# A change to a kernel

A Trainium2 kernel in raw Bass. Each change is traced through the code before it is run; then its result is given, and at the end why.

## The inputs

From the reference program:

~~~python
D_MODEL = 1024
BATCH = 1
SEQ = 512
DEPTH = 2
CHUNK = 64
N_MIXERS = 2
EPS = 1e-6
A_HEADS = 16
A_HEAD_DIM = 64
A_KV_HEADS = 2
A_GROUP = A_HEADS // A_KV_HEADS
A_WINDOW = 128
A_WINDOW_CHUNKS = A_WINDOW // CHUNK
ROPE_THETA = 500000.0
ROPE_DIM = A_HEAD_DIM // 4
A_Q_COLS = A_HEADS * A_HEAD_DIM
A_KV_COLS = A_KV_HEADS * A_HEAD_DIM
A_IN_COLS = A_Q_COLS + 2 * A_KV_COLS
R_HEADS = 4
R_QK_DIM = D_MODEL // R_HEADS
R_V_DIM = 2 * D_MODEL // R_HEADS
R_ROT_BASE = 10000.0
R_QK_COLS = R_HEADS * R_QK_DIM
R_V_COLS = R_HEADS * R_V_DIM
R_IN_COLS = 2 * R_QK_COLS + 2 * R_V_COLS
D_FF = 2816
CONV_WIDTH = 3
N_A_LAYERS = (DEPTH + 1) // 2
N_B_LAYERS = DEPTH // 2
kernel_name = "hybrid_swa_sink_retention_convffn"
_drawn_inputs = setup_inputs
def setup_inputs(seed: int = 0) -> dict:
    key = jax.random.key(seed)
    ks = jax.random.split(key, 14)
    f32 = jnp.float32
    def w(k, shape, fan_in):
        return jax.random.normal(k, shape, f32) * (fan_in ** -0.5)
    return {
        "x": jax.random.normal(ks[0], (BATCH, SEQ, D_MODEL), f32),
        "norm1_g": 1.0 + 0.02 * jax.random.normal(ks[1], (DEPTH, D_MODEL), f32),
        "norm2_g": 1.0 + 0.02 * jax.random.normal(ks[2], (DEPTH, D_MODEL), f32),
        "attn_w_qkv": w(ks[3], (N_A_LAYERS, D_MODEL, A_IN_COLS), D_MODEL),
        "attn_w_o": w(ks[4], (N_A_LAYERS, A_Q_COLS, D_MODEL), A_Q_COLS),
        "attn_q_gain": 1.0 + 0.02 * jax.random.normal(ks[5], (N_A_LAYERS, A_HEAD_DIM), f32),
        "attn_k_gain": 1.0 + 0.02 * jax.random.normal(ks[6], (N_A_LAYERS, A_HEAD_DIM), f32),
        "attn_sinks": 0.5 * jax.random.normal(ks[7], (N_A_LAYERS, A_HEADS), f32),
        "ret_w_in": w(ks[8], (N_B_LAYERS, D_MODEL, R_IN_COLS), D_MODEL),
        "ret_w_o": w(ks[9], (N_B_LAYERS, R_V_COLS, D_MODEL), R_V_COLS),
        "ffn_w_up": w(ks[10], (DEPTH, D_MODEL, 2 * D_FF), D_MODEL),
        "ffn_conv_w": w(ks[11], (DEPTH, CONV_WIDTH, 1, 2 * D_FF), CONV_WIDTH),
        "ffn_conv_b": 0.01 * jax.random.normal(ks[12], (DEPTH, 2 * D_FF), f32),
        "ffn_w_down": w(ks[13], (DEPTH, D_FF, D_MODEL), D_FF),
    }
def setup_inputs(seed=0):
    import zlib
    import numpy as np
    out = dict(_drawn_inputs(seed))
    spreads = {}
    factors = {'attn_q_gain': 8.0,
     'attn_k_gain': 8.0,
     'attn_sinks': 8.0,
     'ffn_conv_b': 4.667,
     'norm2_g': 2.923}
    for name, (base, spread) in spreads.items():
        noise = np.random.default_rng([zlib.crc32(name.encode()), seed]).standard_normal(out[name].shape)
        drawn = base * np.exp(spread * noise) if base else spread * noise
        out[name] = __import__('jax').numpy.asarray(drawn.astype(out[name].dtype))
    for name, factor in factors.items():
        out[name] = (out[name] * factor).astype(out[name].dtype)
    return out
~~~

## The kernel

This version passes the check below. Parts that the changes do not touch are left out, as marked.

~~~python
from contextlib import ExitStack
import numpy as np
import concourse.bass as bass
from concourse import mybir
F32 = mybir.dt.float32
F32R = mybir.dt.float32r
ALU = mybir.AluOpType
ACT = mybir.ActivationFunctionType
AX = mybir.AxisListType
P = 128
D = 1024
S = 512
KT = D // P
PT = S // P
EPS = 1e-6
CHUNK = 64
NCH = S // CHUNK
A_DH, A_KVH = 64, 2
A_ROT = A_DH // 4
A_SCALE = A_DH ** -0.5
ROPE_THETA = 500000.0
R_HEADS = 4
R_QK = D // R_HEADS
R_V = 2 * D // R_HEADS
R_BASE = 10000.0
RV_T = R_V // P
D_FF = 2816
FT = D_FF // P
KH = FT // 2
UW = 2048
DW = KH * P
KVC = 256
KV_ACT = 3
WARM_COLS = 256
WARM_MMS = 6
PAIR_KV = 0
PAIR_Q = 1
PAIR_WO = 3
PAIR_UP = (5, 40)
PAIR_DN = (5 + FT // 2, 40 + FT // 2)
PAIR_RET = PAIR_DN[0] + KT
assert PAIR_RET == 24 and PAIR_RET + 4 * R_HEADS == PAIR_UP[1]
C_DMAS = 6
NORM_A, NORM_F0, NORM_R, NORM_F1 = range(4)
SQ_BASE = (0, KT, 2 * KT, 3 * KT + R_HEADS * RV_T)
SQ_HEAD = 3 * KT
XE_WH, XE_WO, XE_DN0 = 0, KT, 2 * KT
XE_RO = 3 * KT
XE_DN1 = 3 * KT + R_HEADS * KT
TD_QKV = 0
TD_WO = 9
TD_UP0 = TD_WO + 12
TD_RO = TD_UP0 + FT
TD_UP1 = TD_RO + 6 * R_HEADS
ST_A, ST_F0, ST_R, ST_HEAD, ST_F1 = 0, 1, 2, 3, 3 + R_HEADS
BC_F0, BC_R, BC_HEAD, BC_F1 = 0, 1, 2, 2 + R_HEADS
def trunk(nc, xT, w_kv, w_q, w_ao, w_up0, w_dn0, w_ret, w_up1, w_dn1, gains, conv, gain_col, gain_rot, sinks,
          ident_d, rot_a, rot_r, decay, out):
    ctx = ExitStack()
    with ctx:
        def sb(name, shape, dt=F32, scope=ctx):
            return scope.enter_context(nc.sbuf_tensor(name, shape, dt))
        def sem(name):
            return ctx.enter_context(nc.semaphore(name))
# ... lines 65 to 79 left out
        rcol = sb("rcol", [P, 2, PT])
        rbc = sb("rbc", [P, 2, S])
        ps = ctx.enter_context(nc.psum_tensor("ps", [P, 8, S], F32))
# ... lines 83 to 155 left out
        w_hi_ok, w_lo_ok, w_used = sem("w_hi_ok"), sem("w_lo_ok"), sem("w_used")
        tile_done = sem("tile_done")
        h_hi_ok, h_ready = sem("h_hi_ok"), sem("h_ready")
        sq_ok, ssum_ok = sem("sq_ok"), sem("ssum_ok")
        col_done, var_ok, r_ok, bc_done, bc_ok = (sem(n) for n in ("col_done", "var_ok", "r_ok", "bc_done", "bc_ok"))
        xe_ok = sem("xe_ok")
        v_ok, ve_ok = sem("v_ok"), sem("ve_ok")
        evar_ok = sem("evar_ok")
        ksq_ok, kss_ok, kvar_ok, ks_ok, kn_ok, krot_ok = (sem(n) for n in (
# ... lines 165 to 184 left out
        def q_bank(n):
            return (4, 6, 5, 7)[n] if n < PT else 6 + n % 2
        def q_sums(eng, n):
            if n % PT < PT - 1:
                eng.wait_ge(tile_done, TD_QKV + 3 * (n // PT + 1) + n % PT + 1)
            else:
                eng.wait_ge(w_used, 2 * (n // PT + 2))
        def w_sums(eng, h, m):
            if m % 4 < 3:
                eng.wait_ge(tile_done, TD_WO + 3 * (2 * h + m // 4) + m % 4 + 1)
            else:
                eng.wait_ge(w_used, 2 * (PAIR_WO + h) + m // 4 + 1)
        def w_bank(h, m):
            return m % 4 if h else 6 + m % 2
        def score_bank(g, par):
            return 2 * (g % 2) + par
        KT_BANK, TT_BANK, PV_BANK = 2, 4, 5
        GROUPS = [(g // NCH, g % NCH) for g in range(A_KVH * NCH)]
        def kv_cols(k):
            return 1, slice(k * KVC, (k + 1) * KVC)
# ... lines 205 to 215 left out
        def _(sp):
            def load(src, pair, s, cols):
                sp.wait_ge(w_lo_ok, 2 * pair + s - 1)
                sp.dma_start(raw[:, s, 0:cols], src).then_inc(w_loaded[s], 16)
            for k in range(KT):
# ... lines 221 to 223 left out
                if k + 1 >= KV_ACT:
                    kv_load(sp, k + 1)
            sp.dma_start(raw[:, 0, 0:UW // 2], w_q[0][:, 0:UW // 2]).then_inc(q_in, 16)
            sp.dma_start(raw[:, 0, UW // 2:UW], w_q[0][:, UW // 2:UW]).then_inc(w_loaded[0], 16 * (PAIR_Q + 1))
            load(w_q[1], PAIR_Q, 1, UW)
            for s in range(2):
                load(w_q[2 + s], PAIR_Q + 1, s, UW)
            for j in range(2):
                for s in range(2):
                    load(w_ao[2 * j + s], PAIR_WO + j, s, UW)
            def rows(src, i):
                return src[bass.ds(i, 1), :, :].rearrange("o p f -> (o p) f")
            def mlp(layer, w_up, w_dn):
                with sp.Fori(0, FT // 2) as j:
                    for s in range(2):
                        load(rows(w_up, 2 * j + s), PAIR_UP[layer] + j, s, UW)
                with sp.Fori(0, KT) as j:
                    for s in range(2):
                        load(rows(w_dn, 2 * j + s), PAIR_DN[layer] + j, s, DW)
            mlp(0, w_up0, w_dn0)
            with sp.Fori(0, 4 * R_HEADS) as j:
                for s in range(2):
                    load(rows(w_ret, 2 * j + s), PAIR_RET + j, s, UW)
            mlp(1, w_up1, w_dn1)
            for m in range(KT):
                sp.wait_ge(xe_ok, XE_DN1 + m + 1)
                sp.dma_start(out[m], x[:, m, :]).then_inc(o_out, 16)
            sp.wait_ge(o_out, 16 * KT)
        @block.scalar
        def _(act):
            act.dma_start(gain[:, :, :], gains).then_inc(g_in, 16)
            for k in range(1, KV_ACT):
                kv_load(act, k)
            def split(pair, s, cols):
                act.wait_ge(w_loaded[s], 16 * (pair + 1))
                act.wait_ge(w_used, 2 * pair + s - 1)
                nc.scalar.activation(w_hi[:, s, 0:cols], raw[:, s, 0:cols], ACT.Copy).then_inc(w_hi_ok, 1)
            def hi_part(norm, m):
                nc.scalar.activation(h_hi[:, m, :], x[:, m, :], ACT.Copy,
                                     scale=gain[:, norm, m:m + 1]).then_inc(h_hi_ok, 1)
            def hi_tile(norm, m):
                hi_part(norm, m)
                square(SQ_BASE[norm], m, x[:, m, :])
            def square(base, m, src):
                n = base + m
                if not (isinstance(n, int) and n < 2):
                    act.wait_ge(ssum_ok, n - 1)
                nc.scalar.activation(sq[:, m % 2, :], src, ACT.Square).then_inc(sq_ok, 1)
            def broadcast_out(n, which, bank=7):
                act.wait_ge(bc_done, n + 1)
                nc.scalar.activation(rbc[:, which, :], ps[:, bank, :], ACT.Copy).then_inc(bc_ok, 1)
            act.wait_ge(warm_ok, 1)
            nc.scalar.activation(warm[:, :], warm[:, :], ACT.Copy)
# ... lines 277 to 292 left out
            def x_square(k):
                nc.scalar.activation(xsq[:, k, :], x[:, k, :], ACT.Square).then_inc(sq_ok, 1)
# ... lines 295 to 411 left out
            def mlp(layer, last_layer):
                up, dn = PAIR_UP[layer], PAIR_DN[layer]
                def up_pair(j, s, cols, first=False):
                    i = 2 * j + s
                    f = FT * layer + i
                    if first and s == 0:
                        broadcast_out(BC_F1 if layer else BC_F0, 0)
                    for ab in range(2):
                        act.wait_ge(u_ok, 2 * f + ab + 1)
                        c = cvec[:, layer, bass.ds(i, 1), 4 * ab + 2:4 * ab + 4].rearrange("p o f -> p (o f)")
                        nc.scalar.activation(y[:, ab, :], u[:, ab, 2:S + 2], ACT.Identity,
                                             scale=c[:, 0:1], bias=c[:, 1:2]).then_inc(yb_ok, 1)
                    split(up + j + 1, s, cols)
                    act.wait_ge(y_ok, 2 * f + 1)
                    nc.scalar.activation(y[:, 0, :], y[:, 0, :], ACT.Gelu).then_inc(ge_ok, 1)
                    act.wait_ge(gp_ok, f + 1)
                    nc.scalar.activation(g_hi[:, bass.ds(i, 1), :].rearrange("p o f -> p (o f)"), gp[:, :],
                                         ACT.Copy).then_inc(ghi_ok, 1)
                for s in range(2):
                    up_pair(0, s, UW, first=True)
                with act.Fori(1, FT // 2 - 1) as j:
                    for s in range(2):
                        up_pair(j, s, UW)
                for s in range(2):
                    up_pair(FT // 2 - 1, s, DW)
                def down(m, e, cols):
                    if cols:
                        split(dn + m + 1, 0, cols)
                    if not last_layer:
                        act.wait_ge(ssum_ok, SQ_BASE[NORM_R] + m - 1)
                        act.wait_ge(xe_ok, XE_DN0 + m + 1)
                        gv = gain[:, NORM_R, bass.ds(m, 1)]
                        nc.scalar.activation(h_hi[:, bass.ds(m, 1), :].rearrange("p o f -> p (o f)"),
                                             x[:, bass.ds(m, 1), :].rearrange("p o f -> p (o f)"), ACT.Copy,
                                             scale=gv).then_inc(h_hi_ok, 1)
                        nc.scalar.activation(sq[:, e, :], x[:, bass.ds(m, 1), :].rearrange("p o f -> p (o f)"),
                                             ACT.Square).then_inc(sq_ok, 1)
                    if cols:
                        split(dn + m + 1, 1, cols)
                with act.Fori(0, KT // 2 - 1) as j:
                    for e in range(2):
                        down(2 * j + e, e, DW)
                down(KT - 2, 0, DW)
                down(KT - 1, 1, 0 if last_layer else UW)
            mlp(0, False)
            def qkvg(h, first):
                p0 = PAIR_RET if first else PAIR_RET + 4 * h - 1
                pv = PAIR_RET + 1 if first else p0 + 2
                split(p0 + 1, 0, UW)
                rotated(h, 0)
                split(p0 + 1, 1, UW)
                rotated(h, 1)
                if not first:
                    for s in range(2):
                        split(p0 + 2, s, UW)
                split(pv + 1, 0, UW)
                act.wait_ge(w_used, 2 * pv + 2)
                for t in range(PT):
                    nc.scalar.activation(v_hi[:, t, :], ps[:, 4 + t, :], ACT.Copy,
                                         scale=rcol[:, 0, t:t + 1]).then_inc(vhi_ok, 1)
                split(pv + 1, 1, UW)
                for t in range(PT):
                    w = S - t * P
                    act.wait_ge(pf_ok, 4 * h + t + 1)
                    nc.scalar.activation(p_hi[:, t, 0:w], pf[:, t % 2, 0:w], ACT.Copy).then_inc(phi_ok, 1)
                for m in range(2):
                    gate(h, m)
                split(pv + 2, 0, UW)
                for m in range(RV_T):
                    act.wait_ge(o_done, 4 * h + m + 1)
                    square(SQ_HEAD + 4 * h, m, ps[:, m, :])
                gate(h, 2)
                broadcast_out(BC_HEAD + h, 1, bank=5)
                for m in range(2):
                    out_hi(h, m)
                gate(h, 3)
                for m in range(2, RV_T):
                    out_hi(h, m)
                split(pv + 2, 1, UW)
            def gate(h, m):
                act.wait_ge(gx_ok, 4 * h + m + 1)
                nc.scalar.activation(sg[:, m, :], sg[:, m, :], ACT.Silu).then_inc(sg_ok, 1)
            def out_hi(h, m):
                act.wait_ge(ot_ok, 4 * h + m + 1)
                nc.scalar.activation(o_hi[:, m, :], sg[:, m, :], ACT.Copy).then_inc(ohi_ok, 1)
            def rotated(h, s):
                for i in range(2):
                    act.wait_ge(rot_ok, 4 * h + 2 * s + i + 1)
                    nc.scalar.activation(qk_hi[:, 2 * s + i, :], rt[:, 2 * i, :], ACT.Copy).then_inc(qhi_ok, 1)
            act.wait_ge(w_used, 2 * PAIR_RET)
            act.dma_start(tab, rot_r).then_inc(r_in, 16)
            act.dma_start(dec[:, :, :], decay).then_inc(r_in, 16)
            broadcast_out(BC_R, 0)
            qkvg(0, True)
            with act.Fori(1, R_HEADS) as h:
                qkvg(h, False)
            for m in range(KT):
                act.wait_ge(xe_ok, XE_RO + KT * (R_HEADS - 1) + m + 1)
                hi_part(NORM_F1, m)
                square(SQ_BASE[NORM_F1], m, x[:, m, :])
# ... lines 512 to 516 left out
        def _(dve):
            def split(pair, s, cols):
                dve.wait_ge(w_hi_ok, 2 * pair + s + 1)
                nc.vector.tensor_tensor(w_lo[:, s, 0:cols], raw[:, s, 0:cols], w_hi[:, s, 0:cols].bitcast(F32),
                                        ALU.subtract).then_inc(w_lo_ok, 1)
            def lo_tile(norm, m, xm, hm, lm, g):
                dve.wait_ge(h_hi_ok, KT * norm + m + 1)
                nc.vector.scalar_tensor_tensor(lm, xm, g, hm.bitcast(F32), ALU.mult,
                                               ALU.subtract).then_inc(h_ready, 1)
            def lo_static(norm, m):
                lo_tile(norm, m, x[:, m, :], h_hi[:, m, :], h_lo[:, m, :], gain[:, norm, m:m + 1])
            def variance(n, which, width, bank=6):
                dve.wait_ge(col_done, n + 1)
                nc.vector.tensor_scalar(var[:, which, :], ps[:, bank, 0:PT], 1.0 / width, EPS, ALU.mult,
                                        ALU.add).then_inc(var_ok, 1)
            def add_tile(m, bank):
                nc.vector.tensor_tensor(x[:, m, :], ps[:, bank, :], x[:, m, :], ALU.add).then_inc(xe_ok, 1)
# ... lines 534 to 557 left out
            def x_variance():
                variance(ST_A, 0, D, bank=5)
                dve.wait_ge(var_ok, ST_A + 1)
                nc.vector.tensor_scalar(evar[:, :], var[:, 0, :], EPS, None, ALU.mult).then_inc(evar_ok, 1)
# ... lines 562 to 628 left out
            def add_half(h, m):
                w_sums(dve, h, m)
                add_tile(m, w_bank(h, m))
# ... lines 632 to 736 left out
            def mlp(layer, last_layer):
                up, dn = PAIR_UP[layer], PAIR_DN[layer]
                td = (TD_UP0, TD_UP1)[layer]
                def up_pair(j, s, cols, first=False):
                    i = 2 * j + s
                    f = FT * layer + i
                    c = cvec[:, layer, bass.ds(i, 1), :].rearrange("p o f -> p (o f)")
                    if first and s == 0:
                        variance(ST_F1 if layer else ST_F0, 0, D)
                        dve.wait_ge(cst, 4 + layer)
                        dve.wait_ge(bc_ok, (BC_F1 if layer else BC_F0) + 1)
                    dve.wait_ge(tile_done, td + i + 1)
                    nc.vector.tensor_tensor(u[:, 0, 2:S + 2], ps[:, 2 * s, :], rbc[:, 0, :], ALU.mult).then_inc(u_ok, 1)
                    dve.wait_ge(w_used, 2 * (up + j) + s + 1)
                    nc.vector.tensor_tensor(u[:, 1, 2:S + 2], ps[:, 2 * s + 1, :], rbc[:, 0, :],
                                            ALU.mult).then_inc(u_ok, 1)
                    for ab in range(2):
                        dve.wait_ge(yb_ok, 2 * f + ab + 1)
                        nc.vector.scalar_tensor_tensor(y[:, ab, :], u[:, ab, 1:S + 1], c[:, 4 * ab + 1:4 * ab + 2],
                                                       y[:, ab, :], ALU.mult, ALU.add).then_inc(y1_ok, 1)
                    for ab in range(2):
                        dve.wait_ge(y1_ok, 2 * f + ab + 1)
                        nc.vector.scalar_tensor_tensor(y[:, ab, :], u[:, ab, 0:S], c[:, 4 * ab:4 * ab + 1],
                                                       y[:, ab, :], ALU.mult, ALU.add).then_inc(y_ok, 1)
                    split(up + j + 1, s, cols)
                    dve.wait_ge(ge_ok, f + 1)
                    dve.wait_ge(y_ok, 2 * f + 2)
                    nc.vector.tensor_tensor(gp[:, :], y[:, 0, :], y[:, 1, :], ALU.mult).then_inc(gp_ok, 1)
                    dve.wait_ge(ghi_ok, f + 1)
                    gi = (slice(None), bass.ds(i, 1), slice(None))
                    nc.vector.tensor_tensor(g_lo[gi].rearrange("p o f -> p (o f)"), gp[:, :],
                                            g_hi[gi].rearrange("p o f -> p (o f)").bitcast(F32),
                                            ALU.subtract).then_inc(glo_ok, 1)
                for s in range(2):
                    up_pair(0, s, UW, first=True)
                with dve.Fori(1, FT // 2 - 1) as j:
                    for s in range(2):
                        up_pair(j, s, UW)
                for s in range(2):
                    up_pair(FT // 2 - 1, s, DW)
                def down(m, e, cols):
                    if cols:
                        split(dn + m + 1, 0, cols)
                    dve.wait_ge(w_used, 2 * (dn + m) + 2)
                    xm = x[:, bass.ds(m, 1), :].rearrange("p o f -> p (o f)")
                    nc.vector.tensor_tensor(xm, ps[:, 4 + e, :], xm, ALU.add).then_inc(xe_ok, 1)
                    if not last_layer:
                        lo_tile(NORM_R, m, xm, h_hi[:, bass.ds(m, 1), :].rearrange("p o f -> p (o f)"),
                                h_lo[:, bass.ds(m, 1), :].rearrange("p o f -> p (o f)"),
                                gain[:, NORM_R, bass.ds(m, 1)])
                    if cols:
                        split(dn + m + 1, 1, cols)
                with dve.Fori(0, KT // 2 - 1) as j:
                    for e in range(2):
                        down(2 * j + e, e, DW)
                down(KT - 2, 0, DW)
                down(KT - 1, 1, 0 if last_layer else UW)
            mlp(0, False)
            def rotary(p, s, h, first=False):
                dve.wait_ge(w_used, 2 * p + s + 1)
                if first:
                    dve.wait_ge(csr_ok, 2)
                if s == 1:
                    dve.wait_ge(qlo_ok, 4 * h + 2)
                a, b = ps[:, 4 + 2 * s, :], ps[:, 5 + 2 * s, :]
                nc.vector.tensor_tensor(rt[:, 0, :], a, csr[:, 0, :], ALU.mult)
                nc.vector.tensor_tensor(rt[:, 1, :], b, csr[:, 1, :], ALU.mult).then_inc(rt_ok, 1)
                nc.vector.tensor_tensor(rt[:, 2, :], b, csr[:, 0, :], ALU.mult)
                nc.vector.tensor_tensor(rt[:, 3, :], a, csr[:, 1, :], ALU.mult).then_inc(rt_ok, 1)
            def rotated_lo(h, s):
                for i in range(2):
                    n = 2 * s + i
                    dve.wait_ge(qhi_ok, 4 * h + n + 1)
                    nc.vector.tensor_tensor(qk_lo[:, n, :], rt[:, 2 * i, :], qk_hi[:, n, :].bitcast(F32),
                                            ALU.subtract).then_inc(qlo_ok, 1)
            def qkvg(h, first):
                p0 = PAIR_RET if first else PAIR_RET + 4 * h - 1
                pv = PAIR_RET + 1 if first else p0 + 2
                rotary(p0, 0, h, first)
# ... lines 816 to 832 left out
                def p_lo_part(t):
                    dve.wait_ge(phi_ok, 4 * h + t + 1)
                    nc.vector.tensor_tensor(p_lo[:, t, 0:S - t * P], pf[:, t % 2, 0:S - t * P],
                                            p_hi[:, t, 0:S - t * P].bitcast(F32), ALU.subtract).then_inc(plo_ok, 1)
# ... lines 837 to 846 left out
                def gate_in(m):
                    nc.vector.tensor_tensor(sg[:, m, :], ps[:, 4 + m, :], rbc[:, 0, :], ALU.mult).then_inc(gx_ok, 1)
                def normalised(m):
                    dve.wait_ge(sq_ok, SQ_HEAD + 4 * h + m + 1)
                    nc.vector.tensor_tensor(rt[:, m, :], ps[:, m, :], rbc[:, 1, :], ALU.mult).then_inc(on_ok, 1)
                def gated(m):
                    dve.wait_ge(sg_ok, 4 * h + m + 1)
                    dve.wait_ge(on_ok, 4 * h + m + 1)
                    nc.vector.tensor_tensor(sg[:, m, :], rt[:, m, :], sg[:, m, :], ALU.mult).then_inc(ot_ok, 1)
                def o_lo_part(m):
                    dve.wait_ge(ohi_ok, 4 * h + m + 1)
                    nc.vector.tensor_tensor(o_lo[:, m, :], sg[:, m, :], o_hi[:, m, :].bitcast(F32),
                                            ALU.subtract).then_inc(olo_ok, 1)
                dve.wait_ge(w_used, 2 * (pv + 1) + 1)
                for m in range(2):
                    gate_in(m)
                split(pv + 2, 0, UW)
                variance(ST_HEAD + h, 1, R_V, bank=4)
                dve.wait_ge(g_done, h + 1)
                gate_in(2)
                dve.wait_ge(bc_ok, BC_HEAD + h + 1)
                for m in range(2):
                    normalised(m)
                    gated(m)
                o_lo_part(0)
                dve.wait_ge(w_used, 2 * (pv + 1) + 2)
                gate_in(3)
                o_lo_part(1)
                normalised(2)
                gated(2)
                normalised(3)
                gated(3)
                o_lo_part(2)
                o_lo_part(3)
                split(pv + 2, 1, UW)
            def add_head(h, s, e, p):
                if e < 3:
                    dve.wait_ge(tile_done, TD_RO + 6 * h + 3 * s + e + 1)
                else:
                    dve.wait_ge(w_used, 2 * p + s + 1)
                add_tile(4 * s + e, e)
            def add_square(base, m):
# ... lines 889 to 894 left out
            dve.wait_ge(r_in, 32)
            variance(ST_R, 0, D)
            qkvg(0, True)
            with dve.Fori(1, R_HEADS) as h:
                qkvg(h, False)
            for m in range(KT):
                add_head(R_HEADS - 1, m // 4, m % 4, PAIR_UP[1] - 1)
                if m >= 1:
                    lo_static(NORM_F1, m - 1)
# ... lines 904 to 912 left out
        def _(pool):
            steps = [0]
            def step(ins):
                steps[0] += 1
                ins.then_inc(pool_step, 1)
                pool.wait_ge(pool_step, steps[0])
# ... lines 919 to 938 left out
            def add_squares(base, tiles):
                for m in range(tiles):
                    add_square(base, m)
            def inv_root(n, which):
                pool.wait_ge(var_ok, n + 1)
                nc.gpsimd.tensor_tensor(rcol[:, which, :], var[:, which, :], mhalf[:, 0:PT],
                                        ALU.pow).then_inc(r_ok, 1)
# ... lines 946 to 970 left out
            def q_root(n):
                pool.wait_ge(qvar_ok, n + 1)
                nc.gpsimd.tensor_tensor(qs[:, n % 2, :], qvar[:, n % 2, :], mhalf[:, 0:8], ALU.pow).then_inc(qs_ok, 1)
# ... lines 974 to 1038 left out
            add_squares(SQ_BASE[NORM_F0], KT)
            pool.wait_ge(w_used, 2 * PAIR_UP[0])
            nc.gpsimd.memset(u[:, :, 0:2], 0.0).then_inc(cst, 1)
            inv_root(ST_F0, 0)
            add_squares(SQ_BASE[NORM_R], KT)
            inv_root(ST_R, 0)
            pool.wait_ge(r_in, 32)
            pool.wait_ge(bc_ok, BC_R + 1)
            for i in range(2):
                nc.gpsimd.tensor_tensor(csr[:, i, :], tab[:, i, :], rbc[:, 0, :], ALU.mult).then_inc(csr_ok, 1)
            def qkvg(h, first):
                for s in range(2):
                    for i, op in ((0, ALU.subtract), (1, ALU.add)):
                        pool.wait_ge(rt_ok, 4 * h + 2 * s + i + 1)
                        nc.gpsimd.tensor_tensor(rt[:, 2 * i, :], rt[:, 2 * i, :], rt[:, 2 * i + 1, :],
                                                op).then_inc(rot_ok, 1)
                add_squares(SQ_HEAD + 4 * h, RV_T)
                inv_root(ST_HEAD + h, 1)
# ... lines 1057 to 1063 left out
        def _(pe):
            def mm3(dst, st, mv, start, stop):
                nc.tensor.matmul(dst, st[0], mv[0], start=start, stop=False)
                nc.tensor.matmul(dst, st[0], mv[1], start=False, stop=False)
                return nc.tensor.matmul(dst, st[1], mv[0], start=False, stop=stop)
            def weights(s, c0, c1):
                return w_hi[:, s, c0:c1], w_lo[:, s, c0:c1]
            def hidden(k, c0=0, c1=S):
                return h_hi[:, k, c0:c1], h_lo[:, k, c0:c1]
            def unit(pair, s):
                pe.wait_ge(w_lo_ok, 2 * pair + s + 1)
            def columns(n, squares, bank=6):
                pe.wait_ge(ssum_ok, squares)
                for t in range(PT):
                    last = nc.tensor.matmul(ps[:, bank, t:t + 1], ssum[:, t * P:(t + 1) * P], ones[:, :],
                                            start=True, stop=True)
                last.then_inc(col_done, 1)
            def broadcast(n, which, bank=7):
                pe.wait_ge(r_ok, n + 1)
                for t in range(PT):
                    last = nc.tensor.matmul(ps[:, bank, t * P:(t + 1) * P],
                                            rcol[:, which, t:t + 1].to_broadcast([P, P]), ident[:, :],
                                            start=True, stop=True)
                last.then_inc(bc_done, 1)
            pe.wait_ge(zero_ok, 1)
            for _ in range(WARM_MMS):
# ... lines 1090 to 1111 left out
            def q_part(cb, t, s):
                for half in range(2):
                    q_half(cb, t, s, half)
# ... lines 1115 to 1185 left out
            def w_part(h, m):
                for half in range(2):
                    w_half(h, m, half)
# ... lines 1189 to 1296 left out
            def mlp(layer):
                up, dn = PAIR_UP[layer], PAIR_DN[layer]
                norm = (NORM_F0, NORM_F1)[layer]
                def up_pair(j, s, first=False):
                    f = FT * layer + 2 * j + s
                    unit(up + j, s)
                    for ab in range(2):
                        if not first:
                            pe.wait_ge(u_ok, 2 * f - 3 + ab)
                        elif layer == 0:
                            pe.wait_ge(xe_ok, XE_WO + 5 + 2 * s + ab)
                        else:
                            pe.wait_ge(xe_ok, XE_RO + KT * R_HEADS - 3 + 2 * s + ab)
                        for k in range(KT):
                            if first and s == 0 and ab == 0:
                                pe.wait_ge(h_ready, KT * norm + k + 1)
                            c = (ab * KT + k) * P
                            last = mm3(ps[:, 2 * s + ab, :], weights(s, c, c + P), hidden(k), k == 0, k == KT - 1)
                            if first and s == 1 and ab == 0 and k == 3:
                                broadcast(ST_F1 if layer else ST_F0, 0)
                        last.then_inc(w_used if ab else tile_done, 1)
                        if first and s == 0 and ab == 1:
                            columns(ST_F1 if layer else ST_F0, SQ_BASE[norm] + KT)
                for s in range(2):
                    up_pair(0, s, first=True)
                with pe.Fori(1, FT // 2) as j:
                    for s in range(2):
                        up_pair(j, s)
                xe = (XE_DN0, XE_DN1)[layer]
                def down(m, e, wait_g=False):
                    if not (isinstance(m, int) and m < 2):
                        pe.wait_ge(xe_ok, xe + m - 1)
                    for s in range(2):
                        unit(dn + m, s)
                        for k11 in range(KH):
                            k = KH * s + k11
                            if wait_g and (k11 == 0 or k >= FT - 2):
                                pe.wait_ge(glo_ok, FT * layer + (KH if s == 0 else max(k + 1, FT - 2)))
                            last = mm3(ps[:, 4 + e, :], weights(s, k11 * P, (k11 + 1) * P),
                                       (g_hi[:, k, :], g_lo[:, k, :]), k == 0, k == FT - 1)
                        last.then_inc(w_used, 1)
                for e in range(2):
                    down(e, e, wait_g=(e == 0))
                with pe.Fori(1, KT // 2) as j:
                    for e in range(2):
                        down(2 * j + e, e)
            mlp(0)
            def qkvg(h, first):
                p0 = PAIR_RET if first else PAIR_RET + 4 * h - 1
                for s in range(2):
                    unit(p0, s)
                    for e in range(2):
                        if not first:
                            pe.wait_ge(gx_ok, 4 * (h - 1) + 2 * s + e + 1)
                            if s == 0 and e == 0:
                                pe.wait_ge(var_ok, ST_HEAD + h)
                            if s == 0 and e == 1:
                                pe.wait_ge(bc_ok, BC_HEAD + h)
                        elif s == 0:
                            pe.wait_ge(xe_ok, XE_DN0 + 7 + e)
                        if first and s == 1 and e == 1:
                            pe.wait_ge(bc_ok, BC_R + 1)
                        for k in range(KT):
                            if first and s == 0 and e == 0:
                                pe.wait_ge(h_ready, KT * NORM_R + k + 1)
                            last = mm3(ps[:, 4 + 2 * s + e, :], weights(s, (e * KT + k) * P, (e * KT + k + 1) * P),
                                       hidden(k), k == 0, k == KT - 1)
                        if e == 1:
                            last.then_inc(w_used, 1)
                        if first and s == 0 and e == 0:
                            columns(ST_R, SQ_BASE[NORM_R] + KT)
                        if first and s == 0 and e == 1:
                            broadcast(ST_R, 0)
                if not first:
                    project(h - 1, p0 + 1)
                pv = PAIR_RET + 1 if first else p0 + 2
# ... lines 1373 to 1391 left out
                def gate_part(m, first_k, last_k):
                    for k in range(first_k, last_k):
                        c = (m % 2 * KT + k) * P
                        done = mm3(ps[:, 4 + m, :], weights(m // 2, c, c + P), hidden(k), k == 0, k == KT - 1)
                    return done
# ... lines 1397 to 1411 left out
                pe.wait_ge(gx_ok, 4 * h + 2)
                columns(ST_HEAD + h, SQ_HEAD + 4 * (h + 1), bank=4)
                gate_part(2, 6, KT).then_inc(g_done, 1)
                gate_part(3, 0, 1)
                broadcast(ST_HEAD + h, 1, bank=5)
                gate_part(3, 1, KT).then_inc(w_used, 1)
            def project(h, p):
                def part(s, e, first_k, last_k):
                    for k in range(first_k, last_k):
                        if s == 0 and e == 0:
                            pe.wait_ge(olo_ok, 4 * h + k + 1)
                        c = (e * RV_T + k) * P
                        done = mm3(ps[:, e, :], weights(s, c, c + P), (o_hi[:, k, :], o_lo[:, k, :]),
                                   k == 0, k == RV_T - 1)
                    return done
                unit(p, 0)
                for e in range(4):
                    pe.wait_ge(on_ok, 4 * h + e + 1)
                    part(0, e, 0, 2)
                for e in range(4):
                    part(0, e, 2, RV_T).then_inc(w_used if e == 3 else tile_done, 1)
                unit(p, 1)
                for e in range(4):
                    pe.wait_ge(xe_ok, XE_RO + KT * h + e + 1)
                    part(1, e, 0, RV_T).then_inc(w_used if e == 3 else tile_done, 1)
            qkvg(0, True)
            with pe.Fori(1, R_HEADS) as h:
                qkvg(h, False)
            project(R_HEADS - 1, PAIR_UP[1] - 1)
            mlp(1)
def _tables():
    def angles(base, rot, half):
        inv = (np.float64(np.float32(base)) ** (-np.arange(half) * 2.0 / rot)).astype(np.float32)
        return (np.arange(S, dtype=np.float32)[:, None] * inv[None, :]).astype(np.float64)
    half = A_ROT // 2
    a = angles(ROPE_THETA, A_ROT, half)
    cos, sin = np.cos(a), np.sin(a)
    rot_a = np.stack([np.concatenate([cos, cos], 1), np.concatenate([-sin, sin], 1)])
    rot_a = rot_a.reshape(2, PT, P, A_ROT).transpose(2, 0, 1, 3).astype(np.float32)
    b = angles(R_BASE, R_QK, R_QK // 2)
    rot_r = np.stack([np.cos(b).T, np.sin(b).T], 1).astype(np.float32)
    lg = np.log1p(-np.power(2.0, -5.0 - np.arange(R_HEADS)))
    key, query = np.arange(P)[:, None, None], np.arange(S)[None, None, :]
    decay = np.exp(lg[None, :, None] * np.abs(query - key)) * (query // CHUNK >= key // CHUNK) * R_QK ** -0.5
    return np.eye(P, dtype=np.float32), rot_a, rot_r, decay.astype(np.float32)
def kernel(x, norm1_g, norm2_g, attn_w_qkv, attn_w_o, attn_q_gain, attn_k_gain, attn_sinks,
# ... lines 1458 to 1460 left out
    A = np.asarray
# ... lines 1462 to 1464 left out
    def moving(w, cols):
        return w.reshape(2, 4, P, cols).transpose(0, 2, 1, 3).reshape(2, P, 4 * cols)
    def stationary(w, kt, per):
        n = w.shape[1] // P
        return w.reshape(kt, P, n // per, per, P).transpose(2, 1, 3, 0, 4).reshape(n // per, P, per * kt * P)
# ... lines 1470 to 1474 left out
    for layer in range(2):
# ... lines 1476 to 1505 left out
    nc = bacc.Bacc("TRN2", target_bir_lowering=False, num_devices=1)
    args = [nc.dram_tensor(f"in_{n}", a.shape, F32, kind="ExternalInput").ap() for n, a in arrays.items()]
    out = nc.dram_tensor("out", (KT, P, S), F32, kind="ExternalOutput").ap()
    names = list(arrays)
    by = dict(zip(names, args))
    trunk(nc, by["xT"], by["w_kv"], by["w_q"], by["w_ao"], by["w_up0"], by["w_dn0"], by["w_ret"], by["w_up1"],
          by["w_dn1"], by["gains"], by["conv"], by["gain_col"], by["gain_rot"], by["sinks"], by["ident"],
          by["rot_a"], by["rot_r"], by["decay"], out)
    r = run_bass_kernel_spmd(nc, [{f"in_{n}": a for n, a in arrays.items()}], core_ids=[0])
    got = r.results[0]["out"]
    return np.ascontiguousarray(got.reshape(D, S).T).reshape(1, S, D)
~~~

## The check

Each version is built for the chip and then run in the instruction-level simulator with its race detector on. The run must end, and the outputs must be finite and agree with the reference within bounds. A version can fail by a data race, a semaphore race, a deadlock, NaN or inf, wrong values, a read of memory that it has not written, or a refusal by the build. The simulator fills memory that was never written with NaN and refuses most reads of bytes that still belong to an earlier tile.

## Change 1, to the kernel above

~~~diff
--- before.py
+++ after.py
@@ -53,9 +53,9 @@
 TD_RO = TD_UP0 + FT
 TD_UP1 = TD_RO + 6 * R_HEADS
 ST_A, ST_F0, ST_R, ST_HEAD, ST_F1 = 0, 1, 2, 3, 3 + R_HEADS
-BC_F0, BC_R, BC_HEAD, BC_F1 = 0, 1, 2, 2 + R_HEADS
+ROW_F0, ROW_R, ROW_HEAD, ROW_F1 = 0, 1, 2, 1 + R_HEADS
 def trunk(nc, xT, w_kv, w_q, w_ao, w_up0, w_dn0, w_ret, w_up1, w_dn1, gains, conv, gain_col, gain_rot, sinks,
-          ident_d, rot_a, rot_r, decay, out):
+          ident_d, rot_a, rot_r, decay, root_row, out):
     ctx = ExitStack()
     with ctx:
         def sb(name, shape, dt=F32, scope=ctx):
@@ -158,6 +158,7 @@
         h_hi_ok, h_ready = sem("h_hi_ok"), sem("h_ready")
         sq_ok, ssum_ok = sem("sq_ok"), sem("ssum_ok")
         col_done, var_ok, r_ok, bc_done, bc_ok = (sem(n) for n in ("col_done", "var_ok", "r_ok", "bc_done", "bc_ok"))
+        row_out, row_in = sem("row_out"), sem("row_in")
         xe_ok = sem("xe_ok")
         v_ok, ve_ok = sem("v_ok"), sem("ve_ok")
         evar_ok = sem("evar_ok")
@@ -233,17 +234,37 @@
                     load(w_ao[2 * j + s], PAIR_WO + j, s, UW)
             def rows(src, i):
                 return src[bass.ds(i, 1), :, :].rearrange("o p f -> (o p) f")
+            def spread(n, row, which):
+                sp.wait_ge(r_ok, n + 1)
+                sp.dma_start(root_row.rearrange("(t p) -> p t", p=P), rcol[:, which, :],
+                             allow_slow_non_contiguous=True).then_inc(row_out, 16)
+                sp.wait_ge(row_out, 16 * row + 16)
+                sp.dma_start(rbc[:, which, :], root_row.unsqueeze(0).to_broadcast([P, S])).then_inc(row_in, 16)
             def mlp(layer, w_up, w_dn):
-                with sp.Fori(0, FT // 2) as j:
+                for j in range(2):
+                    for s in range(2):
+                        load(w_up[2 * j + s], PAIR_UP[layer] + j, s, UW)
+                spread(ST_F1 if layer else ST_F0, ROW_F1 if layer else ROW_F0, 0)
+                with sp.Fori(2, FT // 2) as j:
                     for s in range(2):
                         load(rows(w_up, 2 * j + s), PAIR_UP[layer] + j, s, UW)
                 with sp.Fori(0, KT) as j:
                     for s in range(2):
                         load(rows(w_dn, 2 * j + s), PAIR_DN[layer] + j, s, DW)
             mlp(0, w_up0, w_dn0)
-            with sp.Fori(0, 4 * R_HEADS) as j:
+            for j in range(2):
                 for s in range(2):
-                    load(rows(w_ret, 2 * j + s), PAIR_RET + j, s, UW)
+                    load(w_ret[2 * j + s], PAIR_RET + j, s, UW)
+            spread(ST_R, ROW_R, 0)
+            for j in range(2, 4):
+                for s in range(2):
+                    load(w_ret[2 * j + s], PAIR_RET + j, s, UW)
+            with sp.Fori(0, R_HEADS - 1) as h:
+                for i in range(4):
+                    for s in range(2):
+                        load(rows(w_ret, 8 * h + 2 * (4 + i) + s), PAIR_RET + 4 * h + 4 + i, s, UW)
+                        if i == 0 and s == 0:
+                            spread(ST_HEAD + h, ROW_HEAD + h, 1)
             mlp(1, w_up1, w_dn1)
             for m in range(KT):
                 sp.wait_ge(xe_ok, XE_DN1 + m + 1)
@@ -269,8 +290,8 @@
                 if not (isinstance(n, int) and n < 2):
                     act.wait_ge(ssum_ok, n - 1)
                 nc.scalar.activation(sq[:, m % 2, :], src, ACT.Square).then_inc(sq_ok, 1)
-            def broadcast_out(n, which, bank=7):
-                act.wait_ge(bc_done, n + 1)
+            def broadcast_out(which, bank):
+                act.wait_ge(bc_done, 1)
                 nc.scalar.activation(rbc[:, which, :], ps[:, bank, :], ACT.Copy).then_inc(bc_ok, 1)
             act.wait_ge(warm_ok, 1)
             nc.scalar.activation(warm[:, :], warm[:, :], ACT.Copy)
@@ -415,13 +436,14 @@
                     i = 2 * j + s
                     f = FT * layer + i
                     if first and s == 0:
-                        broadcast_out(BC_F1 if layer else BC_F0, 0)
+                        split(up + j + 1, s, cols)
                     for ab in range(2):
                         act.wait_ge(u_ok, 2 * f + ab + 1)
                         c = cvec[:, layer, bass.ds(i, 1), 4 * ab + 2:4 * ab + 4].rearrange("p o f -> p (o f)")
                         nc.scalar.activation(y[:, ab, :], u[:, ab, 2:S + 2], ACT.Identity,
                                              scale=c[:, 0:1], bias=c[:, 1:2]).then_inc(yb_ok, 1)
-                    split(up + j + 1, s, cols)
+                    if not (first and s == 0):
+                        split(up + j + 1, s, cols)
                     act.wait_ge(y_ok, 2 * f + 1)
                     nc.scalar.activation(y[:, 0, :], y[:, 0, :], ACT.Gelu).then_inc(ge_ok, 1)
                     act.wait_ge(gp_ok, f + 1)
@@ -454,7 +476,7 @@
                 down(KT - 2, 0, DW)
                 down(KT - 1, 1, 0 if last_layer else UW)
             mlp(0, False)
-            def qkvg(h, first):
+            def qkvg(h, first, final=False):
                 p0 = PAIR_RET if first else PAIR_RET + 4 * h - 1
                 pv = PAIR_RET + 1 if first else p0 + 2
                 split(p0 + 1, 0, UW)
@@ -481,13 +503,19 @@
                     act.wait_ge(o_done, 4 * h + m + 1)
                     square(SQ_HEAD + 4 * h, m, ps[:, m, :])
                 gate(h, 2)
-                broadcast_out(BC_HEAD + h, 1, bank=5)
-                for m in range(2):
-                    out_hi(h, m)
-                gate(h, 3)
-                for m in range(2, RV_T):
-                    out_hi(h, m)
-                split(pv + 2, 1, UW)
+                if final:
+                    broadcast_out(1, bank=5)
+                    for m in range(2):
+                        out_hi(h, m)
+                    gate(h, 3)
+                    for m in range(2, RV_T):
+                        out_hi(h, m)
+                    split(pv + 2, 1, UW)
+                else:
+                    split(pv + 2, 1, UW)
+                    gate(h, 3)
+                    for m in range(RV_T):
+                        out_hi(h, m)
             def gate(h, m):
                 act.wait_ge(gx_ok, 4 * h + m + 1)
                 nc.scalar.activation(sg[:, m, :], sg[:, m, :], ACT.Silu).then_inc(sg_ok, 1)
@@ -501,10 +529,10 @@
             act.wait_ge(w_used, 2 * PAIR_RET)
             act.dma_start(tab, rot_r).then_inc(r_in, 16)
             act.dma_start(dec[:, :, :], decay).then_inc(r_in, 16)
-            broadcast_out(BC_R, 0)
             qkvg(0, True)
-            with act.Fori(1, R_HEADS) as h:
+            with act.Fori(1, R_HEADS - 1) as h:
                 qkvg(h, False)
+            qkvg(R_HEADS - 1, False, True)
             for m in range(KT):
                 act.wait_ge(xe_ok, XE_RO + KT * (R_HEADS - 1) + m + 1)
                 hi_part(NORM_F1, m)
@@ -743,8 +771,9 @@
                     c = cvec[:, layer, bass.ds(i, 1), :].rearrange("p o f -> p (o f)")
                     if first and s == 0:
                         variance(ST_F1 if layer else ST_F0, 0, D)
+                        split(up + j + 1, s, cols)
                         dve.wait_ge(cst, 4 + layer)
-                        dve.wait_ge(bc_ok, (BC_F1 if layer else BC_F0) + 1)
+                        dve.wait_ge(row_in, 16 * (ROW_F1 if layer else ROW_F0) + 16)
                     dve.wait_ge(tile_done, td + i + 1)
                     nc.vector.tensor_tensor(u[:, 0, 2:S + 2], ps[:, 2 * s, :], rbc[:, 0, :], ALU.mult).then_inc(u_ok, 1)
                     dve.wait_ge(w_used, 2 * (up + j) + s + 1)
@@ -758,7 +787,8 @@
                         dve.wait_ge(y1_ok, 2 * f + ab + 1)
                         nc.vector.scalar_tensor_tensor(y[:, ab, :], u[:, ab, 0:S], c[:, 4 * ab:4 * ab + 1],
                                                        y[:, ab, :], ALU.mult, ALU.add).then_inc(y_ok, 1)
-                    split(up + j + 1, s, cols)
+                    if not (first and s == 0):
+                        split(up + j + 1, s, cols)
                     dve.wait_ge(ge_ok, f + 1)
                     dve.wait_ge(y_ok, 2 * f + 2)
                     nc.vector.tensor_tensor(gp[:, :], y[:, 0, :], y[:, 1, :], ALU.mult).then_inc(gp_ok, 1)
@@ -809,7 +839,7 @@
                     dve.wait_ge(qhi_ok, 4 * h + n + 1)
                     nc.vector.tensor_tensor(qk_lo[:, n, :], rt[:, 2 * i, :], qk_hi[:, n, :].bitcast(F32),
                                             ALU.subtract).then_inc(qlo_ok, 1)
-            def qkvg(h, first):
+            def qkvg(h, first, final=False):
                 p0 = PAIR_RET if first else PAIR_RET + 4 * h - 1
                 pv = PAIR_RET + 1 if first else p0 + 2
                 rotary(p0, 0, h, first)
@@ -864,21 +894,38 @@
                 variance(ST_HEAD + h, 1, R_V, bank=4)
                 dve.wait_ge(g_done, h + 1)
                 gate_in(2)
-                dve.wait_ge(bc_ok, BC_HEAD + h + 1)
-                for m in range(2):
-                    normalised(m)
-                    gated(m)
-                o_lo_part(0)
-                dve.wait_ge(w_used, 2 * (pv + 1) + 2)
-                gate_in(3)
-                o_lo_part(1)
-                normalised(2)
-                gated(2)
-                normalised(3)
-                gated(3)
-                o_lo_part(2)
-                o_lo_part(3)
-                split(pv + 2, 1, UW)
+                if final:
+                    dve.wait_ge(bc_ok, 1)
+                    for m in range(2):
+                        normalised(m)
+                        gated(m)
+                    o_lo_part(0)
+                    dve.wait_ge(w_used, 2 * (pv + 1) + 2)
+                    gate_in(3)
+                    o_lo_part(1)
+                    for m in range(2, RV_T):
+                        normalised(m)
+                        gated(m)
+                    o_lo_part(2)
+                    o_lo_part(3)
+                    split(pv + 2, 1, UW)
+                else:
+                    dve.wait_ge(w_used, 2 * (pv + 1) + 2)
+                    gate_in(3)
+                    dve.wait_ge(row_in, 16 * (ROW_HEAD + h) + 16)
+                    normalised(0)
+                    gated(0)
+                    split(pv + 2, 1, UW)
+                    normalised(1)
+                    gated(1)
+                    o_lo_part(0)
+                    normalised(2)
+                    gated(2)
+                    o_lo_part(1)
+                    normalised(3)
+                    gated(3)
+                    o_lo_part(2)
+                    o_lo_part(3)
             def add_head(h, s, e, p):
                 if e < 3:
                     dve.wait_ge(tile_done, TD_RO + 6 * h + 3 * s + e + 1)
@@ -895,8 +942,9 @@
             dve.wait_ge(r_in, 32)
             variance(ST_R, 0, D)
             qkvg(0, True)
-            with dve.Fori(1, R_HEADS) as h:
+            with dve.Fori(1, R_HEADS - 1) as h:
                 qkvg(h, False)
+            qkvg(R_HEADS - 1, False, True)
             for m in range(KT):
                 add_head(R_HEADS - 1, m // 4, m % 4, PAIR_UP[1] - 1)
                 if m >= 1:
@@ -1043,7 +1091,7 @@
             add_squares(SQ_BASE[NORM_R], KT)
             inv_root(ST_R, 0)
             pool.wait_ge(r_in, 32)
-            pool.wait_ge(bc_ok, BC_R + 1)
+            pool.wait_ge(row_in, 16 * ROW_R + 16)
             for i in range(2):
                 nc.gpsimd.tensor_tensor(csr[:, i, :], tab[:, i, :], rbc[:, 0, :], ALU.mult).then_inc(csr_ok, 1)
             def qkvg(h, first):
@@ -1078,7 +1126,7 @@
                     last = nc.tensor.matmul(ps[:, bank, t:t + 1], ssum[:, t * P:(t + 1) * P], ones[:, :],
                                             start=True, stop=True)
                 last.then_inc(col_done, 1)
-            def broadcast(n, which, bank=7):
+            def broadcast(n, which, bank):
                 pe.wait_ge(r_ok, n + 1)
                 for t in range(PT):
                     last = nc.tensor.matmul(ps[:, bank, t * P:(t + 1) * P],
@@ -1312,8 +1360,6 @@
                                 pe.wait_ge(h_ready, KT * norm + k + 1)
                             c = (ab * KT + k) * P
                             last = mm3(ps[:, 2 * s + ab, :], weights(s, c, c + P), hidden(k), k == 0, k == KT - 1)
-                            if first and s == 1 and ab == 0 and k == 3:
-                                broadcast(ST_F1 if layer else ST_F0, 0)
                         last.then_inc(w_used if ab else tile_done, 1)
                         if first and s == 0 and ab == 1:
                             columns(ST_F1 if layer else ST_F0, SQ_BASE[norm] + KT)
@@ -1341,7 +1387,7 @@
                     for e in range(2):
                         down(2 * j + e, e)
             mlp(0)
-            def qkvg(h, first):
+            def qkvg(h, first, final=False):
                 p0 = PAIR_RET if first else PAIR_RET + 4 * h - 1
                 for s in range(2):
                     unit(p0, s)
@@ -1350,12 +1396,10 @@
                             pe.wait_ge(gx_ok, 4 * (h - 1) + 2 * s + e + 1)
                             if s == 0 and e == 0:
                                 pe.wait_ge(var_ok, ST_HEAD + h)
-                            if s == 0 and e == 1:
-                                pe.wait_ge(bc_ok, BC_HEAD + h)
                         elif s == 0:
                             pe.wait_ge(xe_ok, XE_DN0 + 7 + e)
-                        if first and s == 1 and e == 1:
-                            pe.wait_ge(bc_ok, BC_R + 1)
+                        if first and s == 1 and e == 0:
+                            pe.wait_ge(var_ok, ST_R + 1)
                         for k in range(KT):
                             if first and s == 0 and e == 0:
                                 pe.wait_ge(h_ready, KT * NORM_R + k + 1)
@@ -1365,8 +1409,6 @@
                             last.then_inc(w_used, 1)
                         if first and s == 0 and e == 0:
                             columns(ST_R, SQ_BASE[NORM_R] + KT)
-                        if first and s == 0 and e == 1:
-                            broadcast(ST_R, 0)
                 if not first:
                     project(h - 1, p0 + 1)
                 pv = PAIR_RET + 1 if first else p0 + 2
@@ -1412,9 +1454,12 @@
                 pe.wait_ge(gx_ok, 4 * h + 2)
                 columns(ST_HEAD + h, SQ_HEAD + 4 * (h + 1), bank=4)
                 gate_part(2, 6, KT).then_inc(g_done, 1)
-                gate_part(3, 0, 1)
-                broadcast(ST_HEAD + h, 1, bank=5)
-                gate_part(3, 1, KT).then_inc(w_used, 1)
+                if final:
+                    gate_part(3, 0, 1)
+                    broadcast(ST_HEAD + h, 1, bank=5)
+                    gate_part(3, 1, KT).then_inc(w_used, 1)
+                else:
+                    gate_part(3, 0, KT).then_inc(w_used, 1)
             def project(h, p):
                 def part(s, e, first_k, last_k):
                     for k in range(first_k, last_k):
@@ -1435,8 +1480,9 @@
                     pe.wait_ge(xe_ok, XE_RO + KT * h + e + 1)
                     part(1, e, 0, RV_T).then_inc(w_used if e == 3 else tile_done, 1)
             qkvg(0, True)
-            with pe.Fori(1, R_HEADS) as h:
+            with pe.Fori(1, R_HEADS - 1) as h:
                 qkvg(h, False)
+            qkvg(R_HEADS - 1, False, True)
             project(R_HEADS - 1, PAIR_UP[1] - 1)
             mlp(1)
 def _tables():
@@ -1506,11 +1552,12 @@
     nc = bacc.Bacc("TRN2", target_bir_lowering=False, num_devices=1)
     args = [nc.dram_tensor(f"in_{n}", a.shape, F32, kind="ExternalInput").ap() for n, a in arrays.items()]
     out = nc.dram_tensor("out", (KT, P, S), F32, kind="ExternalOutput").ap()
+    root_row = nc.dram_tensor("root_row", (S,), F32, kind="Internal").ap()
     names = list(arrays)
     by = dict(zip(names, args))
     trunk(nc, by["xT"], by["w_kv"], by["w_q"], by["w_ao"], by["w_up0"], by["w_dn0"], by["w_ret"], by["w_up1"],
           by["w_dn1"], by["gains"], by["conv"], by["gain_col"], by["gain_rot"], by["sinks"], by["ident"],
-          by["rot_a"], by["rot_r"], by["decay"], out)
+          by["rot_a"], by["rot_r"], by["decay"], root_row, out)
     r = run_bass_kernel_spmd(nc, [{f"in_{n}": a for n, a in arrays.items()}], core_ids=[0])
     got = r.results[0]["out"]
     return np.ascontiguousarray(got.reshape(D, S).T).reshape(1, S, D)
~~~

### Trace

1. Hunks in order.
 - Constants: BC_* go; ROW_F0=0, ROW_R=1, ROW_HEAD=2, ROW_F1=5.
 - New semaphores row_out and row_in; new DRAM tensor root_row of (512,).
 - SP: `spread` (rcol to root_row to rbc), with the load loops unrolled or regrouped around it.
 - ACT: `broadcast_out` waits bc_done>=1; the calls for F0/F1 and R go; the first split moves up; qkvg gains `final`; the loop shrinks to h=1,2 plus a static h=3.
 - DVE: the same splits move; row_in replaces bc_ok; a new tail order for heads 0..2.
 - Pool: row_in replaces bc_ok before csr.
 - PE: broadcast calls are removed except in head 3; two bc_ok waits go; a var_ok wait is added at s=1,e=0.
 - Host: root_row is allocated and passed.

2. Values of `spread`. The first DMA puts rcol[p,which,t] at root_row[t*128+p]; the second copies all 512 values to each of 128 partitions. The old broadcast gave ps[:,t*128+j] = rcol[j,t] through the identity. Same layout. Shapes are [128,4] to [128,4] and [128,512] to [128,512], all fp32, issued from SP with no cast. The source repeats but the destination names each element once, which the Trainium skill's DMA page allows. The many 4-byte runs number 512 over up to 16 engines, far below the 65,535 limit.

3. Is the DRAM round trip ordered? The same page says queue order does not order two DMAs, so the completion count is needed. `sp.wait_ge(row_out, 16 * row + 16)` stands between them. Rows issued: F0 row 0 waits 16, R row 1 waits 32, heads 0,1,2 wait 48,64,80, F1 row 5 waits 96. Six spreads give exactly 96. Head 3 uses PE, hence ROW_F1 = 1+4 = 5. Counts agree.

4. SP never waits for row_in. Can the next spread overwrite root_row while the prior read is in flight? Each next spread waits `r_ok, n+1`.
 - After F0: r_ok 3 comes from pool after DVE's variance(ST_R), which DVE issues after its row_in>=16 wait.
 - After R: pool itself waits row_in>=32 before any head root.
 - After head h: DVE waits 16*(2+h)+16 before variance of head h+1.
 - After head 2: F1's variance is later on DVE than the 80 wait.
 The same chains keep two row_in DMAs from being in flight together, so a threshold cannot be met by mixed increments.

5. rbc and rcol reuse. rbc[:,0] for R: mlp readers on DVE precede variance(ST_R), which leads to r_ok 3. For F1: gate_in readers of head 3 precede variance(ST_F1). rbc[:,1] for head h+1: normalised of head h precedes variance(h+1). Head 3's ACT write follows bc_done, which follows r_ok 7, again after DVE saw row_in 80. The DMA's read of rcol finishes before row_in's DMA even issues, so the next inv_root is safe by the chains of step 4. From variance(ST_R) on, var[:,which] is rewritten by DVE only after row_in or csr_ok, both after pool's read.

6. ACT lost its bc_done wait before qkvg(0), yet it reads `scale=rcol[:, 0, t:t + 1]` in v_hi. Who orders that with pool's inv_root(ST_R)? `rotated(h, 0)` waits rot_ok, incremented by pool after inv_root(ST_R), and comes before v_hi. Closed. DVE's gate_in reading rbc[:,0] sits behind rotary's `csr_ok, 2`, which pool raises after row_in 32.

7. SP blocking: mlp. load(pair,s) needs split(pair-1,s).
 - mlp(0) issues 5 and 6, then waits r_ok 2. load(6,1) needs split(5,1), whose site is in omitted lines ahead of mlp, since mlp itself starts at up+1.
 - PE up_pair(0,0) uses unit(5,0) only, then columns; DVE variance, pool root. None needs pair 7.
 - ACT `split(up+1,0)` needs w_used 2*5+1=11, which PE raises at unit (5,0). DVE's split precedes its row_in wait and pair 6 slot 0 is loaded.
 - Layer 1 is the same with 40,41: w_used 81.

8. SP blocking: retention. Pairs 24,25 load, then r_ok 3. split(24,1) is in down(KT-1,1,UW), as dn+8=24. Columns come after the first e group of unit (24,0). DVE variance(ST_R) waits r_in 32, from ACT DMAs after w_used 48. No later load is needed.
 Loop h=0: pair 28 s=0 waits split(27,0), which DVE performs before variance(ST_HEAD). Then spread waits r_ok 4. h=1: pair 32, split(31,0), r_ok 5. h=2: pair 36, split(35,0), r_ok 6. Index 8h+2(4+i)+s runs 8..31, covering pairs 28..39. (28,1) loads after the spread; its first user is ACT's split in qkvg(1). No cycle.

9. Nonfinal head tail, h=0 (pv=25). ACT: gate 2 (gx 3), split(27,1) waits w_used 54, meaning unit (26,1); PE raises it in gate_part(3,0,8) without any root. Then gate 3 (gx 4), out_hi. DVE: gate_in(2), wait w_used 54, gate_in(3), row_in 48, normalised(0), gated(0), split(27,1) waits w_hi_ok 56, on. ACT reaches that split without needing ot_ok. Pair (27,1) was loaded before the loop. o_lo_part(0) waits ohi_ok 1 from out_hi after gate 3, satisfied by gx 4. h=1, 2 are the same with +4 pairs. split(27,1) writes w_hi and w_lo slot 1 only after 54. Closed.

10. Final head h=3: p0=35, pv=37, split(39,1). bc_done reaches 1 once and bc_ok 1 once; no other printed caller remains. ACT gate(3) after broadcast_out matches DVE's gate_in(3), which follows gated(0..1) and o_lo_part(0) fed by out_hi(0). No cycle.

11. PSUM banks after removed waits.
 - Bank 6, first qkvg s=1,e=0: the columns(ST_R) output must be read first; `pe.wait_ge(var_ok, ST_R + 1)` closes it.
 - Bank 7, s=1,e=1: the old ACT read is gone, so its bc_ok wait is not needed.
 - Bank 4 in later heads: var_ok>=3+h remains.
 - Bank 5 in later heads: gx_ok>=4(h-1)+2 covers the DVE read, and no ACT `broadcast_out` read exists for heads 0..2.
 - Head 3's bank 5 is read by ACT before DVE's bc_ok wait; PE next writes it in mlp(1) down, far behind DVE increments it waits on. project uses banks 0..3 behind on_ok.
 - Bank 6 in mlp(1) columns: gate_in(2) of head 3 precedes on_ok, which project awaited. ssum reuse is after pool's var_ok wait.

12. Omitted lines include parts of qkvg, add_square and the regions before mlp; pool's head loop is omitted too. The static h=3 passes an integer as h=0 already does, and loop bounds 1..2 plus 3 cover the same heads on ACT, DVE and PE. The printed lines show no fault. root_row is written before each read; no SBUF is added.

13. Weighing: no fault found. The riskiest access is the reuse of root_row and rbc by SP without its own row_in wait; it closes through DVE's and pool's row_in waits ahead of the var_ok and r_ok that gate the next spread. The residual doubt is builder acceptance of the DMA forms. The forecast is a pass.

Verdict before the run: it passes the check (chance of passing: 82 in 100).

### Result

The version passed the check.

## Why change 1 passed

A near version failed with a data race:

~~~text
PsumBankConflict: PSUM bank conflict (core 0): Activation READ(ps) and the earlier PE WRITE(ps) both use PSUM bank 5, partitions 0-31, and nothing orders them: the earlier instruction is PE instruction #4021 and engine Activation is only synchronized with PE instructions through #4014.
Prior Instruction I-6151 :  PE Matmult out=[dt.float32@ps_set+2944:[[4096, 128], [1, 128]]] in=[dt.float32@ident_set:[[128, 128], [1, 128]], dt.float32@rcol_set+7:[[8, 128], [0, 128]]] start_tensor_calc=True stop_tensor_calc=True tile_size=(128, 128) tile_position=(0, 0)  update:S[bc_done]++1
[cut]
~~~

From that version to this one:

~~~diff
--- before.py
+++ after.py
@@ -477,5 +477,5 @@
                 down(KT - 1, 1, 0 if last_layer else UW)
             mlp(0, False)
-            def qkvg(h, first, last=False):
+            def qkvg(h, first, final=False):
                 p0 = PAIR_RET if first else PAIR_RET + 4 * h - 1
                 pv = PAIR_RET + 1 if first else p0 + 2
@@ -504,5 +504,5 @@
                     square(SQ_HEAD + 4 * h, m, ps[:, m, :])
                 gate(h, 2)
-                if last:
+                if final:
                     broadcast_out(1, bank=5)
                     for m in range(2):
@@ -840,5 +840,5 @@
                     nc.vector.tensor_tensor(qk_lo[:, n, :], rt[:, 2 * i, :], qk_hi[:, n, :].bitcast(F32),
                                             ALU.subtract).then_inc(qlo_ok, 1)
-            def qkvg(h, first, last=False):
+            def qkvg(h, first, final=False):
                 p0 = PAIR_RET if first else PAIR_RET + 4 * h - 1
                 pv = PAIR_RET + 1 if first else p0 + 2
@@ -895,5 +895,5 @@
                 dve.wait_ge(g_done, h + 1)
                 gate_in(2)
-                if last:
+                if final:
                     dve.wait_ge(bc_ok, 1)
                     for m in range(2):
@@ -1388,5 +1388,5 @@
                         down(2 * j + e, e)
             mlp(0)
-            def qkvg(h, first, last=False):
+            def qkvg(h, first, final=False):
                 p0 = PAIR_RET if first else PAIR_RET + 4 * h - 1
                 for s in range(2):
@@ -1455,5 +1455,5 @@
                 columns(ST_HEAD + h, SQ_HEAD + 4 * (h + 1), bank=4)
                 gate_part(2, 6, KT).then_inc(g_done, 1)
-                if last:
+                if final:
                     gate_part(3, 0, 1)
                     broadcast(ST_HEAD + h, 1, bank=5)
~~~

The weak place is the guard that makes only head 3 use PE's `broadcast`. ACT now waits a fixed `act.wait_ge(bc_done, 1)`, so head 3's broadcast must be the only increment of `bc_done`.

On PE, `qkvg` also assigns `last = mm3(...)` in its first loop. The near version named its flag `last`, so by Python's scoping that assignment replaced the flag with a matmul result before `if last:` was tested. The replaced value evidently counts as true, so every head took the broadcast branch. Head 0 would then raise `bc_done` to 1, and head 3's ACT wait would already be met.

The message fits. The write at `ps_set+2944` is 5*512 + 384, which is bank 5 with t = 3. `rcol_set+7` is `which` = 1, t = 3, and the write carries `update:S[bc_done]++1`. ACT was synchronized only through PE #4014, before #4021. The reading instruction is cut from the message; it is likely head 3's `broadcast_out(1, bank=5)`.

The name `final` is not reassigned in any printed line. PE therefore issues one broadcast, and a count of 1 means that one has completed. The scoping and the count come from the code, and the bank rule comes from the message and the Trainium skill's PSUM page.

The trace in hindsight. The forecast was right. Step 10 decided it: "bc_done reaches 1 once" is the property the near version lost. It was reached by listing callers. The trace never checked whether the flag keeps its value down to `if final:` past `last = mm3(...)`, so the closest risk was closed only in part.



Step 7 places split(5,1) in left-out lines, and step 12 names the hidden parts of `qkvg` and Pool's head loop as unseen. The pass settles step 13's doubt whether the builder accepts the DMA forms. It also shows no race reported on `root_row` or `rbc` in the simulator; a run on the chip is not run.

To carry over. When a change adds a flag parameter to a long builder function and another engine waits on a fixed count, check that no assignment in the body reuses the flag's name before its test, then count the increments that the branch really emits.
